# A change to a kernel

A Trainium2 kernel in raw Bass. Each change is traced through the code before it is run; then its result is given, and at the end why.

## The inputs

From the reference program:

~~~python
D_MODEL = 1024
BATCH = 1
SEQ = 256
DEPTH = 2
HEAD_DIM = 64
MOBA_HEADS = 4
DIFF_HEADS = 4
DSA_HEADS = 4
DIFF_V_DIM = 2 * HEAD_DIM
IDX_HEADS = 8
IDX_DIM = 64
MOBA_BLOCK = 256
MOBA_TOPK = 3
DSA_TOPK_MAX = 256
ROPE_THETA = 10000.0
EPS = 1e-6
Q_BLOCK = 128
MOBA_Q_CHUNK = 32
D_FF = -(-8 * D_MODEL // (3 * 256)) * 256
MOBA_W = MOBA_HEADS * HEAD_DIM
DIFF_QK_W = DIFF_HEADS * 2 * HEAD_DIM
DIFF_V_W = DIFF_HEADS * DIFF_V_DIM
DSA_W = DSA_HEADS * HEAD_DIM
IDX_Q_W = IDX_HEADS * IDX_DIM
MIX_W = MOBA_W + DIFF_V_W + DSA_W
IN_COLS = 3 * MOBA_W + 2 * DIFF_QK_W + DIFF_V_W + 3 * DSA_W + IDX_Q_W + IDX_DIM + IDX_HEADS
DEPTH_2 = 1
NEG_INF = -1e30
FORCE_SCORE = 1e4
N_BRANCH = 3
GMLP_WIDTH = 1024
GMLP_GROUPS = 4
GMLP_GROUP_DIM = GMLP_WIDTH // GMLP_GROUPS
GMLP_CHUNK = 128
NSA_HEADS = 16
NSA_KV_GROUPS = 4
NSA_HEAD_DIM = 64
NSA_HPG = NSA_HEADS // NSA_KV_GROUPS
NSA_Q_WIDTH = NSA_HEADS * NSA_HEAD_DIM
NSA_KV_WIDTH = NSA_KV_GROUPS * NSA_HEAD_DIM
CMP_BLOCK = 32
def setup_inputs(seed=0):
    out = dict(first_inputs(seed))
    for name, value in second_inputs(seed + 1).items():
        if name != "x":
            out[name + "_2"] = value
    return out
def setup_inputs(seed=0):
    import zlib
    import numpy as np
    out = dict(_drawn_inputs(seed))
    spreads = {}
    factors = {'gmlp_ln_g_2': 5.362,
     'gmlp_ln_b_2': 5.463,
     'nsa_pe_k_2': 64.0,
     'nsa_pe_v_2': 4.14,
     'rnn_ba_2': 8.0,
     'rnn_bx_2': 3.636,
     'gmlp_bs_2': 3.2,
     'nsa_wk1_2': 3.962,
     'nsa_wk2_2': 3.897}
    for name, (base, spread) in spreads.items():
        noise = np.random.default_rng([zlib.crc32(name.encode()), seed]).standard_normal(out[name].shape)
        drawn = base * np.exp(spread * noise) if base else spread * noise
        out[name] = __import__('jax').numpy.asarray(drawn.astype(out[name].dtype))
    for name, factor in factors.items():
        out[name] = (out[name] * factor).astype(out[name].dtype)
    return out
~~~

## The kernel

This version passes the check below. Parts that the changes do not touch are left out, as marked.

~~~python
from contextlib import ExitStack
import numpy as np
import concourse.bass as bass
from concourse import mybir
F32 = mybir.dt.float32
F32R = mybir.dt.float32r
ALU = mybir.AluOpType
ACT = mybir.ActivationFunctionType
AX = mybir.AxisListType
P = 128
SEQ = 256
RT = SEQ // P
D = 1024
KT = D // P
LAYERS = 2
# ... lines 16 to 19 left out
DFF = 2816
COLS = 512
UNIT = COLS
# ... lines 23 to 25 left out
FF_STEP = 256
FF_STEPS = DFF // FF_STEP
# ... lines 28 to 37 left out
Q2, KC2, VC2, KS2, VS2, KW2, VW2, G2, U2 = 0, 1024, 1280, 1536, 1792, 2048, 2304, 2560, 2608
GATES = 48
CMP = 15
KV_GROUPS = 4
# ... lines 42 to 63 left out
def block_one_and_two(nc, t):
    ctx = ExitStack()
    with ctx:
# ... lines 67 to 74 left out
        hT = [sb(f"hT_{s}", [P, KT, SEQ], F32R) for s in ("hi", "lo")]
        mixT = [sb(f"mixT_{s}", [P, KT, SEQ], F32R) for s in ("hi", "lo")]
        ffT = [sb(f"ffT_{s}", [P, 2, SEQ], F32R) for s in ("hi", "lo")]
# ... lines 78 to 80 left out
        probs = sb("probs", [P, 3, COLS])
        probsT = sb("probsT", [P, 3, COLS])
        scr = sb("scr", [P, 2, COLS])
# ... lines 84 to 86 left out
        causal = sb("causal", [P, 3 * P])
# ... lines 88 to 126 left out
        bank = [ctx.enter_context(nc.psum_tensor(f"bank{i}", [P, COLS], F32)) for i in range(8)]
# ... lines 128 to 143 left out
        rows_ready = sem("rows_ready")
        turned = sem("turned")
        turned_hi = sem("turned_hi")
        turned_lo = sem("turned_lo")
# ... lines 148 to 173 left out
        ff_turned = sem("ff_turned")
        ff_hi = sem("ff_hi")
# ... lines 176 to 179 left out
        free = [sem(f"free{r}") for r in range(2)]
# ... lines 181 to 210 left out
        merged_done = sem("merged_done")
# ... lines 212 to 228 left out
        def product(b):
            return b - (b > 6)
        def half_of(b):
            return LAYERS * HALVES + product(b) + 1
        def channels(c):
# ... lines 234 to 239 stand in the diff
            return scr[:, r, 0:P]
        def ffn_elements(c, j):
            if c == 0:
                return 4 * UNIT
            if c == FF_STEPS:
                return 2 * UNIT
            return 6 * UNIT
        @block.sync
        def _(eng):
# ... lines 249 to 255 left out
            def ffn_loads(p0, l, between):
                for j in range(2):
                    n = 4 * UNIT
                    load(p0, j, t["ff_first"][l, :, j * n:(j + 1) * n])
                with eng.Fori(1, FF_STEPS) as c:
                    for j in range(2):
                        load(p0 + c, j, t["ff_loop"][l, c - 1, j])
                between()
# ... lines 264 to 268 left out
            def layer_parameters(l):
                for dst, name in ((hgain, "head_gains"), (lamp, "diff_lambda"), (sub_g[:, :], "diff_subln_g"),
                                  (lam_c[:, :], "lam_init")):
                    eng.dma_start(dst, t[name][l].partition_broadcast(P)).then_inc(par_loaded, 16)
# ... lines 273 to 294 left out
            for dst, name in ((small[:, 0:416], "small2"), (par, "channel2")):
                eng.dma_start(dst, t[name]).then_inc(small_loaded, 16)
# ... lines 297 to 329 left out
        def _(eng):
# ... lines 331 to 344 left out
            with eng.Fori(0, LAYERS) as l:
# ... lines 346 to 348 left out
                def rotate(src, ct, st, n, scale=None, last=False):
# ... lines 350 to 362 left out
                    else:
                        pool(eng.tensor_tensor(a, a, b, ALU.add))
                        pool.wait(eng)
                        eng.wait_ge(hrs_ready, scale[0])
# ... lines 367 to 394 left out
                for s, (c0, i, gains) in enumerate(zip(HEAD_SETS, (2, 3, 5, 6), ((1,), (4,), (0, 3), (2, 5)))):
                    projected(i)
                    for r in range(RT):
                        src = z[:, r, c0:c0 + COLS].rearrange("p (n d) -> p n d", d=HD)
                        rotate(src, [gain_c[:, r, g, :] for g in gains], [gain_s[:, r, g, :] for g in gains], 8,
                               scale=(l * 8 + 2 * s + r + 1, hrs[:, r, :].unsqueeze(2).to_broadcast([P, 8, HD])),
                               last=(r == 1))
# ... lines 402 to 417 left out
        def _(eng):
            def three(out, a, a_cols, j, w, start, stop, first=True, n=COLS):
# ... lines 420 to 424 left out
            def chunk(p, j, n=COLS, bank_read=None, between=None):
                eng.wait_ge(lo_ready[j], p + 2)
                for r in range(RT):
                    if j == 0 and bank_read:
                        bank_read(r)
                    for k in range(4):
                        mm = three(bank[r][:, 0:n], 4 * j + k, slice(r * P, (r + 1) * P), j, k * n,
                                   start=(j == 0 and k == 0), stop=(j == 1 and k == 3), n=n)
                    if j == 1 and r == 0:
                        mm.then_inc(half_ready, 1)
                    if between and r == 0:
                        between()
                mm.then_inc(used[j], 1)
            rows_before = 0
            def turn_half(i, h, src=mix):
                for r in range(RT):
                    n = i * 4 + 2 * h + r
                    eng.wait_ge(rows_ready, n + 1 + rows_before)
                    if h:
                        eng.wait_ge(turned_lo, n - 1)
                    for k in range(4):
                        c = (4 * h + k) * P
                        mm = eng.transpose(bank[6 + r][:, k * P:(k + 1) * P], src[:, r, c:c + P], ident[:, :])
                    mm.then_inc(turned, 1)
            def turn_rows(i, src=mix):
                turn_half(i, 0, src)
                turn_half(i, 1, src)
                eng.wait_ge(turned_lo, i * 4 + 4)
# ... lines 453 to 518 left out
            def ffn(p0, l, norm, bank_read):
                def gate_up(p, c):
# ... lines 521 to 530 left out
                    if is_first:
                        tile(0, 0, 4, 0, 0)
                        turn_half(norm, 1)
                        tile(1, 0, 4, 0, 0).then_inc(used[0], 1)
                        eng.wait_ge(turned_lo, norm * 4 + 4)
# ... lines 536 to 539 left out
                    for r in range(RT):
                        if is_second:
                            bank_read(r)
                        else:
                            eng.wait_ge(gu_free, l * 2 * FF_STEPS + 2 * c - 1 + r)
                        mm = tile(r, 0, 6, 0, 0)
                    mm.then_inc(used[0], 1)
                    if is_second:
                        turn(0)
                    eng.wait_ge(lo_ready[1], p + 2)
                    for r in range(RT):
                        tile(r, 6, 8, 1, 6).then_inc(gu_ready, 1)
                def down(c, first, last, between=None):
                    eng.wait_ge(ff_lo, l * 2 * FF_STEPS + 2 * c + 2)
                    three.act = ffT
                    for kk in range(2):
                        if between and kk == 1:
                            between()
                        j, w0 = (kk, 0) if last else (1, (2 + 2 * kk) * UNIT)
                        if last:
                            eng.wait_ge(lo_ready[j], p0 + FF_STEPS + 2)
                        for n in range(2):
                            for r in range(RT):
                                mm = three(bank[2 + 2 * n + r][:, :], kk, slice(r * P, (r + 1) * P), j,
                                           w0 + n * UNIT, start=(first and kk == 0), stop=(last and kk == 1))
                                if last and kk == 1 and not (r == 1 and n == 1):
                                    mm.then_inc(down_ready, 1)
                        if last or kk == 1:
                            mm.then_inc(used[j], 1)
                    three.act = hT
                def turn(c):
                    for r in range(RT):
                        eng.wait_ge(gu_free, l * 2 * FF_STEPS + 2 * c + 1 + r)
                        for k in range(2):
                            mm = eng.transpose(bank[6 + r][:, k * P:(k + 1) * P],
                                               probs[:, r, k * P:(k + 1) * P], ident[:, :])
                        mm.then_inc(ff_turned, 1)
                three.act = hT
                gate_up(p0, 0)
                gate_up(p0 + 1, 1)
                down(0, True, False)
                turn(1)
                with eng.Fori(2, FF_STEPS - 1) as c:
# ... lines 583 to 585 left out
                last = FF_STEPS - 1
# ... lines 587 to 590 left out
            eng.sem_inc(used[0], 1)
            eng.sem_inc(used[1], 1)
            eng.sem_inc(pv_ready, 1)
            with eng.Fori(0, LAYERS) as l:
# ... lines 595 to 605 left out
                eng.wait_ge(turned_lo, l * 12 + 2)
                three.act = hT
                project(0, 0, between=lambda: turn_half(l * 3, 1))
                eng.wait_ge(turned_lo, l * 12 + 4)
# ... lines 610 to 651 left out
                eng.wait_ge(turned_lo, l * 12 + 6)
# ... lines 653 to 656 left out
                eng.wait_ge(turned_lo, l * 12 + 8)
                chunk(p + 8, 1)
                chunk(p + 9, 0, bank_read=lambda r: eng.wait_ge(out_added, l * 4 + 1 + r))
# ... lines 660 to 662 left out
                eng.wait_ge(turned_lo, l * 12 + 10)
# ... lines 664 to 666 left out
            def product_chunk(b, j, n=COLS):
                chunk(p + b, j, n, (lambda r: eng.wait_ge(free[r], product(b))) if b else None)
            def channel_chunk(b, j):
                if j == 0:
                    for r in range(RT):
                        eng.wait_ge(free[r], product(b))
# ... lines 673 to 684 left out
            def compress(b, j):
                c = 2 * (b - 6) + j
                if c == 0:
                    for r in range(RT):
                        eng.wait_ge(free[r], product(6))
# ... lines 690 to 711 left out
            def group_scores(i):
                g = i % 4
                attend_scores(A + i, lambda h: 2 * g + h // 2, lambda h: (T2_KS, T2_KW)[i // 4] + g)
            def group_values(i):
                c0 = (VS2, VW2)[i // 4] + (i % 4) * HD
                attend_values(A + i, lambda kt, h: z[:, kt, c0:c0 + HD], HD)
# ... lines 718 to 729 left out
            for n in range(2):
                if n == 0:
                    for r in range(RT):
                        eng.wait_ge(free[r], 3)
# ... lines 734 to 744 left out
            eng.wait_ge(free[0], 7)
            eng.wait_ge(free[1], 7)
# ... lines 747 to 776 left out
            product_chunk(9, 1)
            eng.wait_ge(cn_ready, 1)
            for r in range(RT):
                for g in range(KV_GROUPS):
                    mm = eng.transpose(bank[2 + r][:, g * P:(g + 1) * P], probs[:, r, g * P:(g + 1) * P], ident[:, :])
                mm.then_inc(ct_ready, 1)
            product_chunk(10, 0)
# ... lines 784 to 791 left out
                mm.then_inc(cv_ready, 1)
            product_chunk(10, 1)
            eng.wait_ge(cv_done, 2)
            group_scores(0)
# ... lines 796 to 802 stand in the diff
                    if g % 2 == 0:
                        wait_fill(g // 2, (7, 8)[g // 2] + r)
                    mm = eng.matmul(bank[6 + g // 2][:, (g % 2) * SEQ:(g % 2 + 1) * SEQ], lhsT=w_s[:, g, :],
                                    rhs=z[:, r, g * SEQ:(g + 1) * SEQ], start=True, stop=True)
                    if g % 2:
                        mm.then_inc(filled, 1)
            eng.wait_ge(ws_ready, 1)
            mix_positions(0)
            product_chunk(12, 0)
# ... lines 812 to 818 stand in the diff
            attend_turn(A + 2)
            product_chunk(13, 1)
# ... lines 821 to 827 stand in the diff
                if i < 7:
                    attend_turn(A + i + 1)
                one(b, 1)
                three.act = hT
# ... lines 832 to 842 left out
            product_chunk(20, 0)
            turn_half(8, 0)
            product_chunk(20, 1)
# ... lines 846 to 864 stand in the diff
            ffn(p + PAIRS2, LAYERS, 10, lambda r: eng.wait_ge(free[r], product(30)))
        @block.scalar
        def _(eng):
            def split_hi(p, j, n):
                eng.wait_ge(raw_loaded[j], 16 * p + 16)
                eng.wait_ge(used[j], p + 1)
                eng.activation(whi[j][:, 0:n], raw[j][:, 0:n], ACT.Copy).then_inc(hi_ready[j], 1)
            def norm_stats(i):
                for r in range(RT):
                    act(eng.activation(z[:, r, 0:D], x[:, r, :], ACT.Square, accum_out=ssq[:, r:r + 1]))
                act.wait(eng)
                act(eng.activation(ssq[:, 2:4], ssq[:, 0:2], ACT.Ln, bias=eps[:, 0:1], scale=1.0 / D))
                act.wait(eng)
                eng.activation(ssq[:, 4:6], ssq[:, 2:4], ACT.Exp, scale=-0.5).then_inc(rs_ready, 1)
            def turned_hi_copy(i, dst, scale=1.0, halves=(0, 1)):
                for h in halves:
                    for r in range(RT):
                        eng.wait_ge(turned, i * 4 + 2 * h + r + 1)
                        eng.activation(dst[0][:, 4 * h:4 * h + 4, r * P:(r + 1) * P],
                                       bank[6 + r][:, :].rearrange("p (k c) -> p k c", k=4),
                                       ACT.Copy, scale=scale).then_inc(turned_hi, 1)
            def copy_z0(p, l, i, c0, n=COLS):
                eng.wait_ge(half_ready, p)
                eng.activation(z[:, 0, c0:c0 + n], bank[0][:, 0:n], ACT.Copy, scale=ssq[:, 4:5]).then_inc(z_act, 1)
            def head_stats(l, s):
                for r in range(RT):
# ... lines 891 to 903 left out
                    eng.activation(hrs[:, r, :], ssq[:, 8:16], ACT.Exp, scale=-0.5).then_inc(hrs_ready, 1)
# ... lines 905 to 917 left out
            def attend_exp(A, par):
                eng.wait_ge(o_done, A + 1)
                for u in range(3):
# ... lines 921 to 923 left out
                    for h in heads:
                        c = h if u == 0 else 4 + 2 * h + u - 1
                        part = probs[:, u, h * keys:(h + 1) * keys]
# ... lines 927 to 937 left out
            def diff_stats(l, i):
                eng.wait_ge(dsq, l * 2 + i + 1)
                act(eng.activation(ssq[:, 6:10], dstat[:, 0:4], ACT.Ln, bias=eps[:, 0:1], scale=1.0 / (2 * HD)))
# ... lines 941 to 947 stand in the diff
                        if r == 0:
                            eng.wait_ge(rs_ready, norm + 1)
# ... lines 950 to 967 stand in the diff
            eng.wait_ge(const_ready, 4)
            eng.wait_ge(x_loaded, 16 * RT)
            eng.sem_inc(pT_act, 2)
            eng.preload_act_table_set(LN_EXP)
            split_hi(0, 0, 4 * UNIT)
            act.restart(eng)
            with eng.Fori(0, LAYERS) as l:
                p, A = l * PAIRS1, l * NGRP
                hi = lambda i, j: split_hi(p + i, j, 4 * (NARROW if i == 1 else COLS))
                hr = lambda i: l * HALVES + i + 1
                turned_hi_copy(l * 3, hT, halves=(0,))
                split_hi(p, 1, 4 * UNIT)
                turned_hi_copy(l * 3, hT, halves=(1,))
                eng.wait_ge(rows_ready, 12 * l + 4)
# ... lines 982 to 1022 left out
                split_hi(p + 10, 0, ffn_elements(0, 0))
                turned_hi_copy(l * 3 + 2, hT, halves=(0,))
                split_hi(p + 10, 1, ffn_elements(0, 1))
                turned_hi_copy(l * 3 + 2, hT, halves=(1,))
                norm_stats(2 * l + 1)
                def after(pp, j):
                    split_hi(pp, j, 4 * UNIT)
# ... lines 1030 to 1032 left out
            def hi2(b, j):
                n = ffn_elements(0, j) if b == PAIRS2 else 4 * (GATES if b == 4 else COLS)
                split_hi(B2 + b, j, n)
# ... lines 1036 to 1040 left out
            def take(b, r, dst, func, n=COLS, scale=1.0):
                whole(b, r)
                eng.activation(dst, bank[r][:, 0:n], func, scale=scale).then_inc(free[r], 1)
            def fill_copy(n, count, t0):
                eng.wait_ge(filled, count)
# ... lines 1046 to 1055 stand in the diff
                    eng.wait_ge(gx_done, c - 1)
                b, buf = bank[6 + c % 2], probs[:, c % 2, :]
                act(eng.activation(buf[:, 0:SEQ], b[:, 0:SEQ], ACT.Tanh, scale=0.5, bias=sp[:, 88 + c:89 + c]))
                eng.activation(buf[:, SEQ:2 * SEQ], b[:, SEQ:2 * SEQ], ACT.Tanh, scale=0.5,
                               bias=sp[:, 96 + c:97 + c]).then_inc(read67[c % 2], 1)
                act.wait(eng)
                act(eng.activation(headsT[:, c, :], buf[:, 0:SEQ], ACT.Tanh, scale=sp[:, 80 + c:81 + c],
                                   bias=sp[:, 80 + c:81 + c]))
                eng.activation(mix[:, c // 4, (c % 4) * SEQ:(c % 4 + 1) * SEQ], buf[:, 0:SEQ], ACT.Exp,
                               scale=sp[:, 104 + c:105 + c], bias=sp[:, 104 + c:105 + c]).then_inc(u_ready, 1)
            def split_channels(b):
                for r in range(RT):
# ... lines 1068 to 1071 left out
                    for q in range(2):
                        c = 4 * (b - 16) + 2 * r + q
                        ins = eng.activation(channels(c), bank[r][:, q * SEQ:(q + 1) * SEQ], ACT.Identity,
                                             scale=par_cw[:, 4 * c + 3:4 * c + 4], bias=par_cb[:, c:c + 1])
                        if q:
                            ins.then_inc(free[r], 1)
# ... lines 1078 to 1089 left out
            def post_stats():
                eng.wait_ge(squared, 4 * post_squares.calls)
                act.wait(eng)
                for r in range(RT):
                    act(eng.activation(ssq[:, 2 + r:3 + r], ssq[:, 10 + r:11 + r], ACT.Ln, bias=ssq[:, 12 + r:13 + r],
                                       scale=1.0 / D))
                act.wait(eng)
                eng.activation(ssq[:, 4:6], ssq[:, 2:4], ACT.Exp, scale=-0.5).then_inc(rs_ready, 1)
            def row_stats(src, junk):
# ... lines 1099 to 1103 left out
                eng.activation(ssq[:, 4:6], ssq[:, 2:4], ACT.Exp, scale=-0.5).then_inc(rs_ready, 1)
            hi2(0, 1)
            eng.wait_ge(rows_ready, 12 * LAYERS + 4)
# ... lines 1107 to 1127 left out
            for v in range(2):
                whole(7, v)
                eng.activation(sqr[0:COMP, v * SEQ:(v + 1) * SEQ], bank[v][0:COMP, 0:SEQ],
                               ACT.Gelu_apprx_tanh).then_inc(free[v], 1)
# ... lines 1132 to 1155 left out
            eng.activation(bn[:, 28:30], bn[:, 30:32], ACT.Exp, scale=-0.5).then_inc(vrs_ready, 1)
# ... lines 1157 to 1165 left out
            for b in range(12, 19):
# ... lines 1167 to 1174 left out
                if b == 18:
                    for r in range(2):
                        take(b, r, headsT[:, 8 + 2 * r:10 + 2 * r, :].rearrange("p a c -> p (a c)"), ACT.Gelu_apprx_tanh)
                hi2(b + 1, 1)
                if b == 12:
                    turned_hi_copy(7, mixT)
            hi2(20, 0)
            for r in range(2):
                take(19, r, headsT[:, 12 + 2 * r:14 + 2 * r, :].rearrange("p a c -> p (a c)"), ACT.Gelu_apprx_tanh)
            hi2(20, 1)
            eng.preload_act_table_set(EXP_TANH)
            hi2(21, 0)
            turned_hi_copy(8, mixT, halves=(0,))
            branch_gate(20, 0)
            turned_hi_copy(8, mixT, halves=(1,))
            branch_gate(20, 1)
            hi2(21, 1)
            hi2(22, 0); gates(0); gates(1)
            hi2(22, 1); gates(2); gates(3)
            hi2(23, 0); gates(4); gates(5)
            branch_gate(22, 0); branch_gate(22, 1)
            hi2(23, 1); gates(6); gates(7)
            hi2(24, 0)
            act.wait(eng)
            eng.wait_ge(u_ready, 8)
# ... lines 1200 to 1213 stand in the diff
            post_stats()
            hi2(30, 1)
            turned_hi_copy(10, hT)
            eng.wait_ge(x_added, 4)
            row_stats(x, z)
            ffn(B2 + PAIRS2, LAYERS, 6, None)
            for n in range(2):
                def down(r, n=n):
                    if 2 * n + r < 3:
                        eng.wait_ge(down_ready, LAYERS * 3 + 2 * n + r + 1)
                    else:
                        eng.wait_ge(used[1], B2 + PAIRS2 + FF_STEPS + 2)
# ... lines 1226 to 1228 left out
        def _(eng):
            def split_lo(p, j, n):
                eng.wait_ge(hi_ready[j], p + 1)
                eng.tensor_tensor(wlo[j][:, 0:n], raw[j][:, 0:n], whi[j][:, 0:n].bitcast(F32),
                                  ALU.subtract).then_inc(lo_ready[j], 1)
            def gain_rows(r, h, g=gain):
                cols = slice(h * COLS, (h + 1) * COLS)
                eng.tensor_tensor(mix[:, r, cols], x[:, r, cols], g[:, cols], ALU.mult).then_inc(rows_ready, 1)
            def post_gain(n, r, b, nth):
                cols = slice(n * COLS, (n + 1) * COLS)
                eng.wait_ge(squared, 4 * nth + 2 * n + r + 1)
                return eng.tensor_tensor(mix[:, r, cols], b[:, :], gain[:, cols], ALU.mult)
            def turned_lo_copy(i, dst, scale=None, halves=(0, 1)):
                for h in halves:
                    for r in range(RT):
                        n = i * 4 + 2 * h + r
                        eng.wait_ge(turned_hi, n + 1)
                        cols = slice(r * P, (r + 1) * P)
                        high = dst[0][:, 4 * h:4 * h + 4, cols].bitcast(F32)
                        low = dst[1][:, 4 * h:4 * h + 4, cols]
                        src = bank[6 + r][:, :].rearrange("p (k c) -> p k c", k=4)
                        if scale is None:
                            ins = eng.tensor_tensor(low, src, high, ALU.subtract)
                        else:
                            ins = eng.scalar_tensor_tensor(out=low, in0=src, scalar=scale, in1=high,
                                                           op0=ALU.mult, op1=ALU.subtract)
                        ins.then_inc(turned_lo, 1)
# ... lines 1256 to 1259 left out
            def tables(l):
# ... lines 1261 to 1273 left out
                eng.sem_inc(tables_ready, 1)
                eng.tensor_reduce(lam[:, 0:2], scr[:, 0, 0:2 * HD].rearrange("p (a d) -> p a d", a=2), AX.X,
                                  ALU.add).then_inc(lam_sum, 1)
# ... lines 1277 to 1283 left out
            def head_sums(l, s):
                for r in range(RT):
                    eng.wait_ge(squares, l * 8 + 2 * s + r + 1)
                    eng.tensor_reduce(hss[:, r, :], sqr[:, :].rearrange("p (n d) -> p n d", d=HD), AX.X,
                                      ALU.add).then_inc(ssq_ready, 1)
# ... lines 1289 to 1327 left out
            def attend_mask(A, mask):
                for u in range(3):
                    eng.wait_ge(scores, 3 * A + u + 1)
                    n, keys = (4, P) if u == 0 else (2, SEQ)
                    m = mask[:, 0:P] if u == 0 else mask[:, P:3 * P]
                    part = probs[:, u, :].rearrange("p (n k) -> p n k", n=n)
                    dve(eng.tensor_tensor(part, bank[2 + u][:, :].rearrange("p (n k) -> p n k", n=n),
                                          m.unsqueeze(1).to_broadcast([P, n, keys]), ALU.add))
                    dve.wait(eng)
                    top = nmax[:, 0:4] if u == 0 else \
                        nmax[:, 4:8].rearrange("p (n two) -> p n two", two=2)[:, :, u - 1]
                    eng.tensor_reduce(top, part, AX.X, ALU.max, negate=True).then_inc(masked, 1)
# ... lines 1340 to 1354 left out
            def diff_out(A, par):
# ... lines 1356 to 1362 left out
                for r in range(RT):
                    o = bank[5 + r][:, :].rearrange("p (n two d) -> p n two d", two=2, d=W)
                    c = inv[:, 4 * r:4 * r + 4].rearrange("p (n two) -> p n two", two=2)
                    for w in range(2):
                        ins = eng.tensor_tensor(scr[:, w, r * 2 * W:(r + 1) * 2 * W].rearrange("p (n d) -> p n d", d=W),
# ... lines 1368 to 1374 left out
                dve(eng.tensor_tensor(scr[:, 0, :], scr[:, 0, :], scr[:, 1, :], ALU.subtract))
                dve.wait(eng)
                dve(eng.tensor_tensor(scr[:, 1, :], scr[:, 0, :], scr[:, 0, :], ALU.mult))
                dve.wait(eng)
                eng.tensor_reduce(dstat[:, 0:4], scr[:, 1, :].rearrange("p (n d) -> p n d", d=W), AX.X, ALU.add)\
                   .then_inc(dsq, 1)
            def diff_norm(l, i):
                W = 2 * HD
                a4 = scr[:, 0, :].rearrange("p (n d) -> p n d", d=W)
# ... lines 1384 to 1386 left out
                dve(eng.tensor_tensor(mix[:, :, SEQ + 2 * i * W:SEQ + 2 * (i + 1) * W].rearrange("p r (n d) -> p r n d", d=W),
                                      scr[:, 0, :].rearrange("p (r n d) -> p r n d", r=2, d=W),
                                      dstat[:, 4:8].rearrange("p (r n) -> p r n", r=2).unsqueeze(3).to_broadcast([P, 2, 2, W]),
# ... lines 1390 to 1396 stand in the diff
                        if r == 0:
                            eng.wait_ge(rs_ready, norm + 1)
                        eng.wait_ge(silu_ready, n + 1)
# ... lines 1400 to 1406 stand in the diff
                        eng.tensor_tensor(ffT[1][:, :, r * P:(r + 1) * P],
# ... lines 1408 to 1417 stand in the diff
                        if after is None and i == 0:
                            eng.wait_ge(gain_loaded, 16 * 8 + 16)
                        if i < 3:
                            eng.wait_ge(down_ready, l * 3 + i + 1)
                        else:
                            eng.wait_ge(used[1], p0 + FF_STEPS + 2)
# ... lines 1424 to 1426 left out
                        else:
                            eng.tensor_tensor(part, part, bank[2 + i][:, :], ALU.add).then_inc(down_added, 1)
                            after(n, r)
            eng.wait_ge(const_ready, 4)
            for j in range(2):
                eng.sem_inc(lo_ready[j], 1)
            eng.sem_inc(pT_dve, 1)
            eng.sem_inc(o_done, 2)
# ... lines 1435 to 1439 left out
            eng.wait_ge(rows_ready, 4)
            eng.sem_inc(gain_free, 1)
# ... lines 1442 to 1444 left out
            with eng.Fori(0, LAYERS) as l:
                p, A = l * PAIRS1, l * NGRP
                lo = lambda i, j: split_lo(p + i, j, 4 * (NARROW if i == 1 else COLS))
                def take(c0, n, width):
                    return lambda r: mix[:, r, c0:c0 + n * width].rearrange("p (n d) -> p n d", d=width)
# ... lines 1450 to 1495 left out
                eng.sem_inc(rows_ready, 2)
# ... lines 1497 to 1503 left out
                eng.sem_inc(rows_ready, 2)
                turned_lo_copy(l * 3 + 1, mixT, halves=(1,))
                lo(9, 0)
                def add_out(i, r):
# ... lines 1508 to 1512 left out
                    eng.tensor_tensor(part, part, bank[r][:, :], ALU.add).then_inc(out_added, 1)
# ... lines 1514 to 1523 left out
                eng.wait_ge(rows_ready, 12 * l + 12)
                eng.sem_inc(gain_free, 1)
# ... lines 1526 to 1533 left out
                eng.wait_ge(rows_ready, 12 * l + 16)
                eng.sem_inc(gain_free, 1)
                dve.restart(eng)
            A = LAYERS * NGRP
            def lo2(b, j):
                n = ffn_elements(0, j) if b == PAIRS2 else 4 * (GATES if b == 4 else COLS)
                split_lo(B2 + b, j, n)
# ... lines 1541 to 1545 left out
            def take1(b, dst, scale=None):
# ... lines 1547 to 1551 left out
                ins.then_inc(free[1], 1)
# ... lines 1553 to 1561 left out
            def blocks(v, first):
                dst = flat_f.rearrange("p (j v g n) -> p j v g n", v=2, g=KV_GROUPS, n=CMP)
                for g in range(KV_GROUPS):
                    b = bank[6 + g // 2]
                    if g % 2 == 0:
                        eng.wait_ge(filled, first + g // 2)
# ... lines 1568 to 1581 left out
            def gate_of(r, g, branch):
                a = G2 + 12 * g
                return z[:, r, a:a + 12].rearrange("p (h b) -> p h b", b=3)[:, :, branch]
            def group_out(i):
                g, branch = i % 4, 1 + i // 4
# ... lines 1587 to 1589 left out
                for r in range(RT):
                    dve(eng.tensor_tensor(inv[:, 4 * r:4 * r + 4], inv[:, 4 * r:4 * r + 4], gate_of(r, g, branch),
# ... lines 1592 to 1594 left out
                                  bank[5][:, :].rearrange("p (n d) -> p n d", d=HD),
                                  inv[:, :].unsqueeze(2).to_broadcast([P, 8, HD]), ALU.mult).then_inc(o_done, 1)
                eng.wait_ge(o_done, A + i + 3)
                part = mix[:, :, g * SEQ:(g + 1) * SEQ]
# ... lines 1599 to 1617 stand in the diff
                    if q % 2 == 0:
                        eng.wait_ge(free[r], product(b) + 1)
                    src, dst = stage(r)[:, (q % 2) * SEQ:(q % 2 + 1) * SEQ], channels(c)
                    for back in (1, 2, 3):
                        ins = eng.scalar_tensor_tensor(out=dst[:, back:], in0=src[:, 0:SEQ - back],
                                                       scalar=par_cw[:, 4 * c + 3 - back:4 * c + 4 - back],
                                                       in1=dst[:, back:], op0=ALU.mult, op1=ALU.add)
# ... lines 1625 to 1629 left out
            def gated_input(c):
                eng.wait_ge(u_ready, c + 1)
                eng.scalar_tensor_tensor(out=channels(c), in0=probs[:, c % 2, SEQ:2 * SEQ], scalar=1.0,
                                         in1=channels(c), op0=ALU.add, op1=ALU.mult).then_inc(gx_done, 1)
            def post_add(h, r):
                cols = slice(h * COLS, (h + 1) * COLS)
                eng.scalar_tensor_tensor(out=x[:, r, cols], in0=mix[:, r, cols], scalar=ssq[:, 4 + r:5 + r],
                                         in1=x[:, r, cols], op0=ALU.mult, op1=ALU.add).then_inc(x_added, 1)
            lo2(0, 1)
            eng.wait_ge(rs_ready, 5)
            for h in range(2):
                for r in range(RT):
                    part = mix[:, r, h * COLS:(h + 1) * COLS]
                    eng.tensor_scalar(part, part, ssq[:, 4 + r:5 + r], None, ALU.mult).then_inc(rows_ready, 1)
# ... lines 1644 to 1652 left out
            eng.tensor_scalar(sp[:, 16:24], sp[:, 8:16], 1.0, None, ALU.add).then_inc(sp_one, 1)
# ... lines 1654 to 1673 left out
            for r in range(RT):
                eng.wait_ge(free[r], 1)
# ... lines 1676 to 1684 left out
            eng.sem_inc(flat_done, 1)
            take1(2, z[:, 1, Q2 + COLS:Q2 + D], HD ** -0.5); lo2(3, 1)
            lo2(4, 0); take1(3, z[:, 1, KS2:KS2 + COLS]); lo2(4, 1)
            for r in range(RT):
                eng.wait_ge(free[r], 4)
# ... lines 1690 to 1694 left out
            eng.tensor_tensor(flat[1].rearrange("p j m -> p (j m)"), flat_f,
                              flat[0].rearrange("p j m -> p (j m)").bitcast(F32), ALU.subtract).then_inc(flat_lo, 1)
            lo2(5, 1)
            for r in range(RT):
                eng.wait_ge(free[r], 5)
                dve(eng.tensor_scalar(z[:, r, G2:G2 + GATES], z[:, r, G2:G2 + GATES], 0.5, 0.5, ALU.mult, ALU.add))
            lo2(6, 0); fill_copy(F_SK + 1, T2_KS + 2); take1(5, z[:, 1, KW2:KW2 + COLS])
            for r in range(RT):
                eng.wait_ge(free[r], 6)
# ... lines 1704 to 1760 left out
            for r in range(RT):
                eng.wait_ge(free[r], 9)
# ... lines 1763 to 1776 left out
            for r in range(RT):
                eng.wait_ge(cv_ready, r + 1)
                dve(eng.tensor_copy(mix[:, r, 0:COLS], bank[4 - 2 * r][:, :]))
                eng.tensor_copy(mix[:, r, COLS:D], bank[5 - 2 * r][:, :]).then_inc(cv_done, 1)
# ... lines 1781 to 1783 left out
            for r in range(RT):
                v = z[:, r, 0:D]
                dve(eng.tensor_scalar(v, v, bn[:, 24 + 2 * r:25 + 2 * r], bn[:, 28 + r:29 + r], ALU.subtract, ALU.mult))
            lo2(11, 1)
            attend_mask(A, causal)
            dve.wait(eng)
            for r in range(RT):
                dve(eng.tensor_tensor(z[:, r, 0:D], z[:, r, 0:D], gain[:, :], ALU.mult))
            dve.wait(eng)
            eng.sem_inc(gain_free, 1)
            lo2(12, 0)
            attend_copy(A)
            lo2(12, 1)
            eng.wait_ge(gain_loaded, 112)
            for r in range(RT):
# ... lines 1799 to 1806 stand in the diff
                    if g % 2 == 0:
                        eng.wait_ge(filled, F_MIX + 2 * r + g // 2)
                    u = z[:, r, U2 + g * SEQ:U2 + (g + 1) * SEQ]
                    ins = eng.scalar_tensor_tensor(out=u, in0=bank[6 + g // 2][:, (g % 2) * SEQ:(g % 2 + 1) * SEQ],
                                                   scalar=par_bs[:, g:g + 1], in1=u, op0=ALU.add, op1=ALU.mult)
                    if g % 2:
                        ins.then_inc(read67[g // 2], 1)
                    else:
                        dve(ins)
            gated_rows(0)
# ... lines 1817 to 1824 stand in the diff
                attend_copy(A + i)
                if b == 12:
                    gated_rows(1)
# ... lines 1828 to 1830 left out
                    eng.sem_inc(rows_ready, 4)
                if b in (13, 15):
                    merge(b)
                lo2(b + 1, 1)
                if b == 12:
                    turned_lo_copy(7, mixT)
            group_out(7)
            eng.sem_inc(rows_ready, 4)
            lo2(20, 0); lo2(20, 1)
            lo2(21, 0)
            turned_lo_copy(8, mixT)
            lo2(21, 1)
            lo2(22, 0); gated_input(0); gated_input(1)
            merge(21)
# ... lines 1845 to 1847 left out
            gx = z[:, :, 0:D]
            eng.wait_ge(gx_done, 8)
            dve(eng.scalar_tensor_tensor(out=gx, in0=mix[:, :, :], scalar=1.0, in1=gx, op0=ALU.add, op1=ALU.mult))
            lo2(24, 0)
            merge(23)
# ... lines 1853 to 1857 left out
            for c in range(8):
                dve(eng.tensor_tensor_scan(headsT[:, c, :], mix[:, c // 4, (c % 4) * SEQ:(c % 4 + 1) * SEQ],
                                           channels(c), 0.0, ALU.mult, ALU.add))
# ... lines 1861 to 1877 stand in the diff
                whole(28, r)
                post_gain(0, r, bank[r], 0).then_inc(free[r], 1)
            lo2(29, 1)
            lo2(30, 0)
            for r in range(RT):
                whole(29, r)
                post_gain(1, r, bank[r], 0).then_inc(free[r], 1)
            eng.wait_ge(free[0], product(30))
            eng.wait_ge(free[1], product(30))
            eng.sem_inc(gain_free, 1)
# ... lines 1888 to 1894 left out
            turned_lo_copy(10, hT, halves=(0,))
            lo2(30, 1)
            turned_lo_copy(10, hT, halves=(1,))
# ... lines 1898 to 1909 left out
def halves(w):
    n = w.shape[1] // COLS
    return w.reshape(2, KT // 2, P, n, COLS).transpose(3, 0, 2, 1, 4).reshape(n, 2, P, KT // 2 * COLS)
def ffn_layout(gate, up, down):
# ... lines 1914 to 1917 left out
    first = gu[0]
    second = np.concatenate([gu[1:, :, 6 * UNIT:], dn[:-1]], 2)
    loop = np.stack([gu[1:, :, :6 * UNIT], second], 1)
    last = dn[-1].reshape(P, 2, 2 * UNIT).transpose(1, 0, 2)
    return first, loop, last
def layout(i):
# ... lines 1924 to 1931 left out
    t["next_first"] = np.stack([t["w1_groups"][1, 0], halves(kv)[0]])
# ... lines 1933 to 1935 left out
    t["w1_out"] = np.stack([halves(g) for g in i["w_out"]])
# ... lines 1937 to 1947 left out
    first = [0.8 - 0.6 * np.exp(-0.3 * l) for l in range(LAYERS + 1)]
    t["lam_init"] = np.array([[v, 1.0 - v] for v in first], np.float32)
# ... lines 1950 to 1952 left out
    u, v, q, kc, vc, ks, vs, kw, vw, ng, xr, rg, ma, mb, mc = np.split(w2, np.cumsum(widths)[:-1], axis=1)
    half = lambda a, n: a[:, n * COLS:(n + 1) * COLS]
    cols = [kc, vc, q, ks, vs, kw, vw, v, u]
# ... lines 1956 to 1962 stand in the diff
    t["w2_comp"] = comp.reshape(2, 2, 4, P, COLS).transpose(0, 1, 3, 2, 4).reshape(2, 2, P, 4 * COLS)
    wk2 = i["nsa_wk2_2"][0].reshape(2, P, HD).transpose(1, 0, 2)
    wk2 = np.concatenate([wk2, wk2], 2).reshape(P, 256)
# ... lines 1966 to 1978 left out
def kernel(**inputs):
# ... lines 1980 to 1985 left out
    t["out"] = nc.dram_tensor("out_x", (SEQ, D), F32, kind="ExternalOutput").ap()
# ... lines 1987 to 1989 left out
~~~

## The check

Each version is built for the chip and then run in the instruction-level simulator with its race detector on. The run must end, and the outputs must be finite and agree with the reference within bounds. A version can fail by a data race, a semaphore race, a deadlock, NaN or inf, wrong values, a read of memory that it has not written, or a refusal by the build. The simulator fills memory that was never written with NaN and refuses most reads of bytes that still belong to an earlier tile. The race detector takes semaphore waits and drains, with what follows from them, as order. Queue order serves between TensorE's matmuls and transposes, except in the row-tile case below; on another engine it does not order a compute instruction's write after an earlier compute instruction's read, whatever the distance. It also counts as data races, when nothing orders them, two engines on one PSUM bank and 32-partition quadrant, reads included; two matmuls from different row tiles of one tiling mode into one bank and quadrant; and two Pool instructions in which different Q7 cores both read or both write the same 16 partitions, the cores being counted from each operand's start partition. A wait on an engine's compute instruction covers its earlier compute instructions. Most reads of SBUF or PSUM bytes last written under another tensor's name are refused, padding included.

## Change 1, to the kernel above

~~~diff
--- before.py
+++ after.py
@@ -234,6 +234,8 @@
             return z[:, c // 4, (c % 4) * SEQ:(c % 4 + 1) * SEQ]
         def stage(r):
             return headsT[:, 16 + 2 * r:18 + 2 * r, :].rearrange("p a c -> p (a c)")
+        def gate_buffer(b):
+            return probs if b == 25 else scr
         def merged(r, n):
             return z[:, r, U2 + n * COLS:U2 + (n + 1) * COLS]
         def scr_ik(r):
@@ -796,7 +798,7 @@
             product_chunk(11, 0)
             attend_turn(A)
             product_chunk(11, 1)
-            group_values(0); group_scores(1)
+            group_scores(1); group_values(0)
             def mix_positions(r):
                 eng.wait_ge(vn_ready, r + 1)
                 for g in range(4):
@@ -812,7 +814,7 @@
             attend_turn(A + 1)
             mix_positions(1)
             product_chunk(12, 1)
-            group_values(1); group_scores(2)
+            group_scores(2); group_values(1)
             turn_rows(7, z[:, :, U2:U2 + D])
             three.act = mixT
             product_chunk(13, 0)
@@ -821,7 +823,9 @@
             three.act = hT
             for b, i in ((14, 2), (15, 3), (16, 4), (17, 5), (18, 6), (19, 7)):
                 one = channel_chunk if b >= 16 else product_chunk
-                group_values(i); group_scores(i + 1) if i < 7 else None
+                if i < 7:
+                    group_scores(i + 1)
+                group_values(i)
                 if b == 15:
                     three.act = mixT
                 one(b, 0)
@@ -846,19 +850,23 @@
             turn_half(8, 1)
             eng.wait_ge(turned_lo, 36)
             for b in range(21, 28):
-                three.act = (mixT if b % 2 else hT)
-                if b == 25:
+                three.act = (mixT if b in (21, 23, 26, 27) else hT)
+                if b == 26:
                     eng.wait_ge(yc_lo, 1)
                 for j in range(2):
                     product_chunk(b, j)
+                    if (b, j) == (27, 0):
+                        turn_half(9, 0, z[:, :, U2:U2 + D])
                     if b in (21, 22):
                         c = 4 * (b - 21) + 2 * j
                         gates(c)
                         gates(c + 1)
-            turn_rows(9, z[:, :, U2:U2 + D])
-            three.act = mixT
-            for b in (28, 29):
-                product_chunk(b, 0); product_chunk(b, 1)
+            eng.wait_ge(turned_lo, 38)
+            chunk(p + 28, 0, COLS, lambda r: eng.wait_ge(free[r], product(28)),
+                  between=lambda: turn_half(9, 1, z[:, :, U2:U2 + D]))
+            eng.wait_ge(turned_lo, 40)
+            product_chunk(28, 1)
+            product_chunk(29, 0); product_chunk(29, 1)
             three.act = hT
             turn_half(10, 0)
             eng.wait_ge(turned_lo, 42)
@@ -941,7 +949,7 @@
                 act.wait(eng)
                 eng.activation(dstat[:, 4:8], ssq[:, 6:10], ACT.Exp, scale=-0.5).then_inc(drs, 1)
             def ffn(p0, l, norm, after_n):
-                def step(c, n0, n1, out=bank):
+                def step(c, n0, n1, out=bank, last=False):
                     split_hi(p0 + c + 1, 0, n0)
                     for r in range(RT):
                         n = l * 2 * FF_STEPS + 2 * c + r
@@ -950,18 +958,21 @@
                         eng.wait_ge(gu_ready, n + 1)
                         eng.activation(sqr[:, r * FF_STEP:(r + 1) * FF_STEP], out[r][:, 0:FF_STEP],
                                        ACT.Silu, scale=ssq[:, 4 + r:5 + r]).then_inc(silu_ready, 1)
-                    split_hi(p0 + c + 1, 1, n1)
+                    if not last:
+                        split_hi(p0 + c + 1, 1, n1)
                     for r in range(RT):
                         n = l * 2 * FF_STEPS + 2 * c + r
                         eng.wait_ge(ff_turned, n + 1)
                         eng.activation(ffT[0][:, :, r * P:(r + 1) * P],
                                        bank[6 + r][:, 0:2 * P].rearrange("p (k c) -> p k c", k=2),
                                        ACT.Copy).then_inc(ff_hi, 1)
+                    if last:
+                        split_hi(p0 + c + 1, 1, n1)
                 eng.preload_act_table(ACT.Silu)
                 step(0, ffn_elements(1, 0), ffn_elements(1, 1), bank[4:6])
                 with eng.Fori(1, FF_STEPS - 1) as c:
                     step(c, ffn_elements(1, 0), ffn_elements(1, 1))
-                step(FF_STEPS - 1, 2 * UNIT, 2 * UNIT)
+                step(FF_STEPS - 1, 2 * UNIT, 2 * UNIT, last=True)
                 eng.preload_act_table_set(LN_EXP)
                 if after_n is not None:
                     after_n(p0 + FF_STEPS + 1, 0)
@@ -1046,10 +1057,10 @@
                 eng.activation(headsT[:, t0:t0 + 2, :], bank[6][:, :].rearrange("p (m c) -> p m c", m=2),
                                ACT.Copy).then_inc(read67[0], 1)
             def branch_gate(b, r):
-                n = {12: 0, 14: 1, 20: 2, 22: 3, 24: 4, 26: 5}[b]
+                n = {12: 0, 14: 1, 20: 2, 22: 3, 24: 4, 25: 4}[b]
                 if n:
                     eng.wait_ge(merged_done, 2 * n)
-                take(b, r, scr[:, r, :], ACT.Tanh, scale=0.5)
+                take(b, r, gate_buffer(b)[:, r, :], ACT.Tanh, scale=0.5)
             def gates(c):
                 eng.wait_ge(filled, F_GATE + c)
                 if c >= 2:
@@ -1200,14 +1211,16 @@
             eng.activation(headsT[:, 0:8, :], headsT[:, 0:8, :], ACT.Sqrt).then_inc(root_ready, 1)
             eng.preload_act_table_set(EXP_TANH)
             hi2(24, 1)
+            hi2(25, 0); branch_gate(24, 0); branch_gate(24, 1); hi2(25, 1)
             eng.wait_ge(yc_ready, 1)
             eng.wait_ge(used[1], B2 + 23 + 2)
             eng.activation(mixT[0][:, :, :], headsT[:, 0:8, :], ACT.Copy).then_inc(yc_hi, 1)
-            hi2(25, 0); branch_gate(24, 0); branch_gate(24, 1); hi2(25, 1)
-            hi2(26, 0); hi2(26, 1)
-            hi2(27, 0); branch_gate(26, 0); branch_gate(26, 1); hi2(27, 1)
-            hi2(28, 0); hi2(28, 1)
-            turned_hi_copy(9, mixT, scale=0.5)
+            hi2(26, 0); branch_gate(25, 0); branch_gate(25, 1); hi2(26, 1)
+            hi2(27, 0); hi2(27, 1)
+            hi2(28, 0)
+            turned_hi_copy(9, mixT, scale=0.5, halves=(0,))
+            hi2(28, 1)
+            turned_hi_copy(9, mixT, scale=0.5, halves=(1,))
             eng.preload_act_table_set(LN_EXP)
             hi2(29, 0); post_squares(0, bank, lambda r: whole(28, r)); hi2(29, 1)
             hi2(30, 0); post_squares(1, bank, lambda r: whole(29, r))
@@ -1390,7 +1403,7 @@
                                       ALU.mult))
                 dve.wait(eng)
             def ffn(p0, l, norm, after):
-                def step(c, n0, n1, out=bank):
+                def step(c, n0, n1, out=bank, last=False):
                     split_lo(p0 + c + 1, 0, n0)
                     for r in range(RT):
                         n = l * 2 * FF_STEPS + 2 * c + r
@@ -1400,7 +1413,8 @@
                         eng.scalar_tensor_tensor(out=probs[:, r, 0:FF_STEP], in0=out[r][:, FF_STEP:2 * FF_STEP],
                                                  scalar=ssq[:, 4 + r:5 + r], in1=sqr[:, r * FF_STEP:(r + 1) * FF_STEP],
                                                  op0=ALU.mult, op1=ALU.mult).then_inc(gu_free, 1)
-                    split_lo(p0 + c + 1, 1, n1)
+                    if not last:
+                        split_lo(p0 + c + 1, 1, n1)
                     for r in range(RT):
                         n = l * 2 * FF_STEPS + 2 * c + r
                         eng.wait_ge(ff_hi, n + 1)
@@ -1408,10 +1422,12 @@
                                           bank[6 + r][:, 0:2 * P].rearrange("p (k c) -> p k c", k=2),
                                           ffT[0][:, :, r * P:(r + 1) * P].bitcast(F32), ALU.subtract)\
                            .then_inc(ff_lo, 1)
+                    if last:
+                        split_lo(p0 + c + 1, 1, n1)
                 step(0, ffn_elements(1, 0), ffn_elements(1, 1), bank[4:6])
                 with eng.Fori(1, FF_STEPS - 1) as c:
                     step(c, ffn_elements(1, 0), ffn_elements(1, 1))
-                step(FF_STEPS - 1, 2 * UNIT, 2 * UNIT)
+                step(FF_STEPS - 1, 2 * UNIT, 2 * UNIT, last=True)
                 for n in range(2):
                     for r in range(RT):
                         i = 2 * n + r
@@ -1599,19 +1615,19 @@
                 dve(eng.tensor_tensor(part, part, sqr[:, :].rearrange("p (r c) -> p r c", r=2), ALU.add))
                 dve.wait(eng)
             def merge(b):
-                n = (b // 2) % 2
-                first = b < 16
+                n = (b // 2) % 2 if b < 24 else b - 26
+                first, gate = b < 16, gate_buffer(b - 1 if b < 26 else b - 2)
                 for r in range(RT):
                     whole(b, r)
                     eng.wait_ge(free[r], product(b))
-                    dst = merged(r, n) if first else scr[:, r, :]
-                    eng.scalar_tensor_tensor(out=dst, in0=scr[:, r, :], scalar=1.0, in1=bank[r][:, :],
+                    dst = merged(r, n) if first else gate[:, r, :]
+                    eng.scalar_tensor_tensor(out=dst, in0=gate[:, r, :], scalar=1.0, in1=bank[r][:, :],
                                              op0=ALU.add, op1=ALU.mult).then_inc(free[r], 1)
                     eng.wait_ge(free[r], product(b) + 1)
                     if first:
                         eng.sem_inc(merged_done, 1)
                     else:
-                        eng.tensor_tensor(merged(r, n), merged(r, n), scr[:, r, :], ALU.add).then_inc(merged_done, 1)
+                        eng.tensor_tensor(merged(r, n), merged(r, n), gate[:, r, :], ALU.add).then_inc(merged_done, 1)
             def convolve(b):
                 for q in range(4):
                     c, r = 4 * (b - 16) + q, q // 2
@@ -1799,8 +1815,8 @@
                 eng.tensor_tensor(z[:, r, 0:D], z[:, r, 0:D], gain[:, :], ALU.add).then_inc(vn_ready, 1)
             eng.wait_ge(vn_ready, 2)
             eng.sem_inc(gain_free, 1)
+            attend_mask(A + 1, causal)
             group_out(0)
-            attend_mask(A + 1, causal)
             def gated_rows(r):
                 eng.wait_ge(free[r], product(12))
                 for g in range(4):
@@ -1817,8 +1833,8 @@
             for b in range(12, 19):
                 i = b - 11
                 if b > 12:
+                    attend_mask(A + i, causal)
                     group_out(i - 1)
-                    attend_mask(A + i, causal)
                 if b in (17, 18):
                     convolve(b - 1)
                 lo2(b + 1, 0)
@@ -1861,17 +1877,23 @@
             lo2(24, 1)
             dve.wait(eng)
             eng.tensor_tensor(headsT[:, 0:8, :], headsT[:, 0:8, :], headsT[:, 8:16, :], ALU.mult).then_inc(yc_ready, 1)
-            lo2(25, 0)
+            lo2(25, 0); lo2(25, 1)
             eng.wait_ge(yc_hi, 1)
             eng.tensor_tensor(mixT[1][:, :, :], headsT[:, 0:8, :], mixT[0][:, :, :].bitcast(F32), ALU.subtract)\
                .then_inc(yc_lo, 1)
-            lo2(25, 1)
-            lo2(26, 0); merge(25); lo2(26, 1)
-            lo2(27, 0); lo2(27, 1)
-            lo2(28, 0); merge(27); lo2(28, 1)
+            lo2(26, 0); lo2(26, 1)
+            lo2(27, 0)
+            merge(26)
+            eng.wait_ge(merged_done, 10)
+            eng.sem_inc(rows_ready, 2)
+            lo2(27, 1)
+            lo2(28, 0)
+            turned_lo_copy(9, mixT, 0.5, halves=(0,))
+            merge(27)
             eng.wait_ge(merged_done, 12)
-            eng.sem_inc(rows_ready, 4)
-            turned_lo_copy(9, mixT, 0.5)
+            eng.sem_inc(rows_ready, 2)
+            lo2(28, 1)
+            turned_lo_copy(9, mixT, 0.5, halves=(1,))
             eng.wait_ge(gain_loaded, 16 * 7 + 16)
             lo2(29, 0)
             for r in range(RT):
@@ -1956,7 +1978,7 @@
     def branch(gate, w):
         return [half(gate, 0), half(w, 0), half(gate, 1), half(w, 1)]
     a, b, c = i["w_br_a_2"][0], i["w_br_b_2"][0], i["w_br_c_2"][0]
-    cols += branch(ma, a) + [xr, rg] + branch(mb, b) + branch(mc, c) + [i["w_o_2"][0]]
+    cols += branch(ma, a) + [xr, rg] + branch(mb, b) + [mc, c, i["w_o_2"][0]]
     t["w2_groups"] = halves(np.concatenate(cols, 1))
     t["w2_narrow"] = ng.reshape(2, KT // 2, P, GATES).transpose(0, 2, 1, 3).reshape(2, P, KT // 2 * GATES)
     comp = np.stack([i["nsa_wk1_2"][0].reshape(COMP_K, P, SEQ), i["nsa_wv1_2"][0].reshape(COMP_K, P, SEQ)], 2)
~~~

### Trace

1. Hunks in diff order.
- `gate_buffer`: `probs` for 25, else `scr`.
- PE: `group_scores(i + 1)` now precedes `group_values(i)` (banks 2-4 against bank 5), in three places.
- PE 21..29: `three.act` choice, `yc_lo` wait at 26, `turn_half(9, 0)` after chunk (27,0), `turn_half(9, 1)` inside chunk (28,0), waits on `turned_lo` 38 and 40.
- ACT `ffn`: in the last step `split_hi(.., 1, ..)` follows the ffT copies.
- ACT `branch_gate`: key 26 becomes 25 with n = 4, and the destination is `gate_buffer(b)`.
- ACT 24..28: `branch_gate(24)` precedes the `yc_ready` wait; the turned copies of 9 are split by halves.
- DVE `ffn`: the same move for `split_lo`.
- DVE `merge`: n, gate buffer.
- DVE: `attend_mask(A + i)` before `group_out(i - 1)`.
- DVE tail: lo2(25..28), two merges, `rows_ready` +2 twice.
- Layout: `[mc, c, w_o]` in place of interleaved halves.

2. Do the weight columns match? The old slots 24..27 were mc0, c0, mc1, c1; they are now mc0, mc1, c0, c1, with w_o still 28 and 29. `three.act` is mixT for 21, 23, 26, 27 and hT for 22, 24, 25, so gates multiply hT and c multiplies yc. `merge(26)` has n = 0 and gate_buffer(24) = scr; `merge(27)` has n = 1 and gate_buffer(25) = probs. For 13, 15, 21, 23 the gate is b-1, scr, and n is as before. Values agree.

3. Counts of `free[r]`. `product(24)` = 23. Gate 24 takes it to 24, gate 25 to 25, merge 26 to 26, merge 27 to 27. PE waits: chunk 25 for 24, 26 for 25, 27 for 26, 28 for 27. `merge(26)` waits `free >= 25`, the increment of `branch_gate(25, r)`, and a wait covers earlier ACT instructions, so scr from gate 24 is covered as well. `merge(27)` waits 26, DVE's own increment, but the earlier wait for 25 already covers probs of that r. The counts agree.

4. Can `branch_gate(24)` overwrite scr too early now that it precedes the `yc_ready` wait? It waits `merged_done >= 8`: merges 13, 15, 21, 23 give two each, so merge(23) has finished reading scr. It also needs whole chunk 24, whose j = 1 half needs `lo2(24, 1)`, a DVE instruction after the scans; anything DVE did with scr in left-out 1853-1857 is covered too.

5. probs as a gate buffer: the last users before are `gated_input`, reading `probs[:, c % 2, SEQ:2 * SEQ]`, and the ACT gates. ACT waits `yc_ready`, which DVE raises after `wait_ge(gx_done, 8)`, before `branch_gate(25)`. The next user could be `post_squares`, whose destination is left out; it needs chunk 28, and chunk (28,0) contains `turn_half(9, 1)`, waiting `rows_ready` raised after `merged_done` 12. Both probs reads of merge(27) are then over. The buffer is exclusive.

6. Is there a cycle in the tail? ACT: hi2(25,0) needs chunk (24,0); gate 24 and hi2(25,1) need chunk (24,1), hence `lo2(24, 1)`, which DVE issues before `yc_ready`. DVE lo2(25,0), lo2(25,1) follow, then it waits `yc_hi`, which ACT raises after hi2(25,1) and `yc_ready`. PE runs 25 on hT, then waits `yc_lo`. ACT hi2(26,0), gate 25, hi2(26,1) need only chunk 25. DVE: lo2(26,*), lo2(27,0) (hi2(27,0) needs chunk (26,0)), merge(26), rows +2, lo2(27,1). PE: chunk (27,0), turn (9,0), chunk (27,1). DVE lo2(28,0) needs chunk (27,0); the half-0 lo copy needs ACT's half-0 hi copy, after hi2(28,0). Then merge(27), rows +2, lo2(28,1), where hi2(28,1) needs chunk (27,1). PE meanwhile waits `turned_lo` 38, then `lo_ready[0]` for 28 and `free` 27, turns half 1, and waits 40; ACT and DVE reach the half-1 copies. All move.

7. mixT overwritten under readers? The yc copy waits `used[1] >= B2 + 25`: `used` starts at 1 and is p+2 after pair p, so pair 23, the last mixT reader, is done; 24 and 25 read hT. ACT's half-0 copy of 9 writes mixT slots 0..3 while chunk (27,1) may run; that chunk reads `4 * j + k` = 4..7. Chunk (27,0), reader of 0..3, precedes the transposes whose `turned` ACT waits for. Half 1 writes 4..7 after `turn_half(9, 1)`, which follows chunk (27,1), while chunk (28,0) reads 0..3. DVE's mixT[1] copies wait `turned_hi`. Disjoint in every pairing.

8. Turn indices for i = 9: half 0 waits rows 41, 42 and half 1 waits 43, 44, plus `turned_lo` 37 and 38. Two increments of 2 fit after 40. Half 0 reads columns 0..511 of U2, which is merged n = 0 for both rows; half 1 reads n = 1. Banks 6 and 7 were last read by the gates: ACT's `u_ready`, then DVE `gated_input`, then `rows_ready`, orders the overwrite. The PSUM page of the Trainium skill says that two engines on one bank and quadrant at once collide; the chain, and `turned_lo` for half 1, excludes that.

9. Attention: may scores(i+1) overwrite banks 2-4 while `attend_copy(A + i)` still reads a transpose there? The body of `attend_scores` is left out. The printed `sem_inc(pT_act, 2)` and `sem_inc(pT_dve, 1)` are credits for a group that does not exist, which fits a scores wait on the previous group's copies; nothing printed contradicts it.

10. Does `attend_mask(A + i)` overwrite probs before turn(i-1) read it? Mask waits `scores` of group i, a PE instruction after `attend_turn(A + i - 1)`, so the transposes are covered, and ACT's exp(i-1), which read nmax, came before that turn. Bank 5: values(i) follows `attend_copy(A + i)` on DVE, which comes after `group_out(i - 1)`; its data dependence covers the bank 5 read. Exp(i) may now overlap group_out(i-1), but `wait_ge(o_done, A + 1)` with two credits means group i-2 is finished, and the `par` argument is there for two buffers. The value passed in block two is left out.

11. Cycle check for the attention, b = 12..14: PE runs scores(2), values(1), turn_rows(7), chunk (13,0), turn(2). DVE copies turn 7 at the end of b = 12, then mask(2), group_out(1), lo2(14,0), copy(2). At i = 7 only values(7) is issued, and `group_out(7)` follows the loop. Nothing waits backward.

12. `ffn` last step: c = 10 and pair p0+11. ACT now awaits `ff_turned` of step 10 before `split_hi(p0 + 11, 1)`. PE's `turn(10)` needs `gu_free` only; pair p0+11 j = 1 is first needed in the last `down`, kk = 1, which needs `ff_lo` anyway. The exact PE order at 587-590 is left out, but `down` with last set must follow `turn(10)`, since it waits `ff_lo`. whi[1] still waits `used[1]`, and wlo[1] waits `hi_ready`. The move only delays.

13. Weighing: no fault is certain or visible. The riskiest new access is the half-0 overwrite of mixT during chunk (27,1), closed by `4 * j + k` in `chunk` and by the `turned` wait. What remains open are the unseen waits of `attend_scores` and the `par` in block two. The forecast is a pass.

Verdict before the run: it passes the check (chance of passing: 83 in 100).

### Result

The version failed with a data race.

~~~text
RaceCondition: Single-core race (core 0)
WRITE(ffT_hi) without proper synchronization with prior op READ(ffT_hi) which is PE instruction #1522, but this WRITE is only synchronized with PE instructions through #1512.
Prior Instruction I-2051 :  PE Matmult out=[dt.float32@bank4_set:[[512, 128], [1, 512]]] in=[dt.float32r@wlo1_set+2560:[[3072, 128], [1, 512]], dt.float32r@ffT_hi_set+256:[[512, 128], [1, 128]]] start_tensor_calc=False stop_tensor_calc=False tile_size=(128, 128) tile_position=(0, 0) 
Current Instruction I-5453 : ACT Activation wait:S[ff_turned]>=R[Activation_tmp_5444] out=[dt.float32r@ffT_hi_set:[[512, 128], [256, 2], [1, 128]]] in=[dt.float32@bank6_set:[[512, 128], [1, 256]], 0, 1, 0] func=ActivationFunctionType.Copy  update:S[ff_hi]++1
~~~

## Trying a fix

The message sets ACT's write of `ffT_hi`, r = 0, against PE #1522, while the write knows PE only through #1512. The read has `wlo1` at 2560 = 4 * 512 + 512, `ffT_hi` at 256 and bank 4: `down` without `last`, kk = 1, n = 1, r = 0. Pair p0 + 10 ends in `down(9)`, which raises `used[1]` to p0 + 12. Before the change, step 10 called `split_hi(p0 + 11, 1, n1)` first, and its wait for p0 + 12 freed `ffT`. Moving it behind the copies left only `ff_turned`; `turn(10)` likely sits inside `down(9)` through `between`. The repair must restore that wait before the first copy. ACT alone suffices: DVE's `ffT[1]` writes wait `ff_hi` and inherit it. Both blocks share this helper, and the looped steps keep their split first.

~~~diff
--- before.py
+++ after.py
@@ -959,5 +959,7 @@
                         eng.activation(sqr[:, r * FF_STEP:(r + 1) * FF_STEP], out[r][:, 0:FF_STEP],
                                        ACT.Silu, scale=ssq[:, 4 + r:5 + r]).then_inc(silu_ready, 1)
-                    if not last:
+                    if last:
+                        eng.wait_ge(used[1], p0 + c + 2)
+                    else:
                         split_hi(p0 + c + 1, 1, n1)
                     for r in range(RT):
~~~

With c = 10 the wait asks for p0 + 12, exactly what the moved split asked for, so every matmul of `down(9)` precedes both `ffT` copies. `down(9)` needs `ff_lo` of step 9, pair p0 + 10 and, if `turn(10)` sits inside it, `gu_free` of step 10, which rests on ACT instructions ahead of the new wait, so no cycle arises, and the next `used[1]` increment follows `ff_lo` of step 10. The remaining risk lies in block two, likely not yet reached: the left-out waits of `attend_scores` and the buffers chosen by `par` in the reordered attention. Chance of passing: 77 in 100.

The patched version passed the check.

The run confirms that one wait on `used[1]` before ACT's copies closes the reported race; DVE inherits it through `ff_hi`. The message already shows that the transpose counted by the reported copy's `ff_turned` wait stands at or before PE #1512, ahead of the read #1522; that `turn(10)` is called through the `between` of `down(9)` fits this but rests on left-out lines. The patched version was not run on a chip. The patch cures the fault. It gives up overlap of both `ffT` copies with down(9), but keeps them ahead of the moved splits. The attention and tail hunks passed together with it.

## Why change 1 failed

An overwrite must be ordered after the last reads of the old data. A wait supplies that whichever buffer it names, since a wait on an engine's compute instruction covers that engine's earlier compute instructions. Before the change, the `eng.wait_ge(used[j], p + 1)` inside `split_hi` guarded a weight buffer by name and protected `ffT` as well. A chip is exposed too (not run): the architecture page of the Trainium skill calls unsynchronised access by two engines to the same memory a real hazard.

The trace in hindsight. Step 12 went wrong. It visited the right hunk but asked only about the instruction that moved later: "whi[1] still waits `used[1]`", "The move only delays". The `ffT` copies moved earlier relative to that wait, and nobody listed who read `ffT` before. `down` sets `three.act = ffT` and ends with `mm.then_inc(used[j], 1)`, the increment that `split_hi` waited for. The printed hook `if between and kk == 1` allows PE work inside a `down`, ahead of its second half's reads. `turn` itself waits only for `gu_free`, which comes from the gate side and says nothing of down(9).

The step's remark that the final `down` follows turn(10) concerns the readers of the new data, not those of the old. The DVE copy into `ffT[1]` lost its cover the same way, since it waits only `ff_hi`; in the patched version ACT's restored wait reaches it through that semaphore. Step 12's other counts hold. Step 13 then named only the waits of `attend_scores` and `par` as open; it dropped the PE order at 587-590, which step 12 had called left out and which bears on where `turn(10)` stands against the reads of down(9).

To carry over. When a wait-carrying instruction is moved behind others on its queue, list every buffer that those others overwrite and check whether the moved wait was what ordered them after the old readers, even if it guards a different buffer by name.
